# A change to a kernel

A Trainium2 kernel in raw Bass. Each change is traced through the code before it is run; then its result is given, and at the end why.

## The inputs

From the reference program:

~~~python
D_MODEL = 1024
BATCH = 1
SEQ = 1024
DEPTH = 1
DEC_BATCH = 8
DEC_SEQ = 1
PAST_LEN = 1024
PAGE_SIZE = 128
HEAD_DIM = 64
N_HEADS = 8
N_KV_HEADS = 2
GQA_GROUP = N_HEADS // N_KV_HEADS
WINDOW = 128
D_ATTN = N_HEADS * HEAD_DIM
D_KV = N_KV_HEADS * HEAD_DIM
D_LRU = 256
N_LRU_BLOCKS = 4
LRU_BLOCK = D_LRU // N_LRU_BLOCKS
LRU_CONV = 4
LRU_C = 8.0
D_SC = 256
SC_CONV = 3
D_MIX = D_ATTN + D_LRU + D_SC
D_IN = D_ATTN + 2 * D_KV + 2 * D_LRU + 3 * D_SC
D_FF = 2816
FFN_CONV = 3
EPS = 1e-6
kernel_name = "hymba_style_swa_rglru_shortconv_decoder_step"
_drawn_inputs = setup_inputs
def setup_inputs(seed: int = 0) -> dict:
    key = jax.random.key(seed)
    ks = jax.random.split(key, 32)
    nrm = jax.random.normal
    f32 = jnp.float32
    win = min(WINDOW, PAST_LEN)
    u = jax.random.uniform(ks[20], (DEPTH, D_LRU), f32, 0.9, 0.999)
    s = u ** (1.0 / LRU_C)
    lam = jnp.log(s) - jnp.log1p(-s)
    return {
        "x_prompt": nrm(ks[0], (BATCH, SEQ, D_MODEL), f32),
        "x_sample": nrm(ks[1], (DEC_BATCH, DEC_SEQ, D_MODEL), f32),
        "cache_k": nrm(ks[2], (DEPTH, DEC_BATCH, win, N_KV_HEADS, HEAD_DIM), f32),
        "cache_v": nrm(ks[3], (DEPTH, DEC_BATCH, win, N_KV_HEADS, HEAD_DIM), f32),
        "state_rglru": 0.5 * nrm(ks[4], (DEPTH, DEC_BATCH, D_LRU), f32),
        "state_lru_conv": 0.5 * nrm(ks[5], (DEPTH, DEC_BATCH, LRU_CONV - 1, D_LRU), f32),
        "state_sconv": 0.5 * nrm(ks[6], (DEPTH, DEC_BATCH, SC_CONV - 1, D_SC), f32),
        "state_ffn_conv": 0.5 * nrm(ks[7], (DEPTH, DEC_BATCH, FFN_CONV - 1, 2 * D_FF), f32),
        "g_mix": 1.0 + 0.02 * nrm(ks[8], (DEPTH, D_MODEL), f32),
        "w_in": nrm(ks[9], (DEPTH, D_MODEL, D_IN), f32) * D_MODEL ** -0.5,
        "sinks": 0.5 * nrm(ks[10], (DEPTH, N_HEADS), f32),
        "lru_conv_w": nrm(ks[11], (DEPTH, LRU_CONV, D_LRU), f32) * LRU_CONV ** -0.5,
        "lru_conv_b": 0.01 * nrm(ks[12], (DEPTH, D_LRU), f32),
        "lru_wa": nrm(ks[13], (DEPTH, N_LRU_BLOCKS, LRU_BLOCK, LRU_BLOCK), f32) * LRU_BLOCK ** -0.5,
        "lru_ba": 0.01 * nrm(ks[14], (DEPTH, D_LRU), f32),
        "lru_wi": nrm(ks[15], (DEPTH, N_LRU_BLOCKS, LRU_BLOCK, LRU_BLOCK), f32) * LRU_BLOCK ** -0.5,
        "lru_bi": 0.01 * nrm(ks[16], (DEPTH, D_LRU), f32),
        "lru_lambda": lam,
        "sc_conv_w": nrm(ks[17], (DEPTH, SC_CONV, D_SC), f32) * SC_CONV ** -0.5,
        "g_out": 1.0 + 0.02 * nrm(ks[18], (DEPTH, D_MIX), f32),
        "w_out": nrm(ks[19], (DEPTH, D_MIX, D_MODEL), f32) * D_MIX ** -0.5,
        "g_ffn": 1.0 + 0.02 * nrm(ks[21], (DEPTH, D_MODEL), f32),
        "w_up": nrm(ks[22], (DEPTH, D_MODEL, 2 * D_FF), f32) * D_MODEL ** -0.5,
        "ffn_conv_w": nrm(ks[23], (DEPTH, FFN_CONV, 2 * D_FF), f32) * FFN_CONV ** -0.5,
        "w_down": nrm(ks[24], (DEPTH, D_FF, D_MODEL), f32) * D_FF ** -0.5,
        "g_final": 1.0 + 0.02 * nrm(ks[25], (D_MODEL,), f32),
    }
def setup_inputs(seed=0):
    import zlib
    import numpy as np
    out = dict(_drawn_inputs(seed))
    spreads = {}
    factors = {'sinks': 8.0,
     'lru_ba': 8.0,
     'lru_bi': 8.0,
     'g_out': 29.919,
     'g_final': 21.907,
     'g_ffn': 7.19}
    for name, (base, spread) in spreads.items():
        noise = np.random.default_rng([zlib.crc32(name.encode()), seed]).standard_normal(out[name].shape)
        drawn = base * np.exp(spread * noise) if base else spread * noise
        out[name] = __import__('jax').numpy.asarray(drawn.astype(out[name].dtype))
    for name, factor in factors.items():
        out[name] = (out[name] * factor).astype(out[name].dtype)
    return out
~~~

## The kernel

This version passes the check below. Parts that the changes do not touch are left out, as marked.

~~~python
from contextlib import ExitStack
import numpy as np
import concourse.bass as bass
from concourse import mybir
F32 = mybir.dt.float32
F32R = mybir.dt.float32r
ALU = mybir.AluOpType
ACT = mybir.ActivationFunctionType
P = 128
D = 1024
KD = D // P
SEQ = 1024
# ... lines 13 to 65 left out
    after, order = {}, []
# ... lines 67 to 73 left out
    for t in range(NT):
        put(27 + t, ("norm", "B", t), "A")
    for i in range(UNITS):
        if i == 9:
            put(("early", i), ("norm", "A", 0), "A")
        if i >= 2:
            put(("step", i), ("pv", i - 2), "V")
        if i in (0, 2, 3):
            put(("step", i), ("sample", i), "V")
        if i == 13:
            put(("late", i), ("norm", "C", 0), "A")
    put(OUT_JOB0, ("pv", UNITS - 2), "V")
    put(OUT_JOB0, ("norm", "A", 1), "A")
    put(OUT_JOB0 + 1, ("pv", UNITS - 1), "V")
    for o, name in ((3, "C1"), (5, "A2"), (8, "C2"), (11, "X0"), (16, "X1")):
        put(OUT_JOB0 + o, ("norm", name[0], int(name[1])), "A")
    put(("first", "c12"), ("norm", "X", 2), "A")
    return after, order
AFTER, ORDER = pe_tasks()
TASK = {name: n for n, (name, _) in enumerate(ORDER)}
SIDE = [name for name, _ in ORDER if name[0] == "sample" or name in (("norm", "A", 0), ("norm", "C", 0), ("norm", "A", 1))]
MAIN = [name for name, _ in ORDER if name not in SIDE]
SQ_STEPS = (("x", 0), ("x", 1), ("x", 2), ("B", 0), ("A", 0), ("C", 0), ("A", 1), ("C", 1), ("A", 2), ("C", 2))
def last_job(s):
    if s < 2:
        return FIRST_JOBS.index((s, NT - 1))
    if s < SB_SLOT0:
        return NT * (s + 1) - 1
    if s < Z_SLOTS:
        return OUT_JOB0 - 2 + s - SB_SLOT0
    return OUT_JOB0 + max(o for o in range(NT * KD) if out_slot(o) == s)
def out_block(o):
    t, i = divmod(o, KD)
    return KD - 1 - i if t == 1 else i
def out_slot(o):
    t, i = divmod(o, KD)
    return OUT_SLOT0 + (i, KD - 1 - i if i < HALF else KD + i - HALF, 3 * HALF - 1 - i if i < HALF else KD + i)[t]
def split_of(s):
    if s in (SPLIT, SPLIT + 1):
        return s
    if s in (SB_SLOT0, SB_SLOT0 + 1):
        return 2 + s - SB_SLOT0
    if OUT_SLOT0 <= s < FFN_SLOT0:
        return (1, 0, 2, 3, 1, 0, 2, 3, 3, 2, 0, 1, 1, 0, 2, 3)[s - OUT_SLOT0]
    if s >= FFN_SLOT0:
        return s % 4
    return s % SPLIT
def split_before(s):
# ... lines 122 to 128 stand in the diff
    "p1": ("a11", "b11", "A", True), "p2": ("a12", "b21", "A", False),
    "p6": ("S2", "D2", "B", True), "p7": ("S3", "D3", "B", False), "p4": ("a22", "D4", "B", False),
    "p5": ("S1", "D1", "C", True), "p3": ("S4", "b22", "C", False),
    "g1": ("a11", "t2a", "E", True), "g2": ("a12", "t2b", "E", False),
    "u1": ("a21", "t2a", "F", True), "u2": ("a22", "t2b", "F", False),
}
FIRST_PRODUCTS = {
    "c12": (("a11", "b12"), ("a12", "b22"), "C"), "c22": (("a21", "b12"), ("a22", "b22"), "D"),
    "c11": (("a11", "b11"), ("a12", "b21"), "A"), "c21": (("a21", "b11"), ("a22", "b21"), "B"),
    "g2": (("a11", "t2a"), ("a12", "t2b"), "E"), "u2": (("a21", "t2a"), ("a22", "t2b"), "F"),
}
# ... lines 140 to 146 stand in the diff
DVE_READS = ("V2", "V3", "c22", "c21", "c12")
def product_at(n, name):
    if n == 0:
        return FIRST_ORDER.index(name) + 1
    return len(FIRST_ORDER) + len(UP_ORDER) * (n - 1) + UP_ORDER.index(name) + 1
def parts_by(n):
    return len(FIRST_PARTS) + len(PARTS) * n
def part_at(n, name):
    if n == 0:
        return FIRST_PARTS.index(name) + 1
    return parts_by(n - 1) + (SECOND_PARTS if n == 1 else PARTS).index(name) + 1
def part_used(n, name):
    if n == 0:
        return max((product_at(0, p) for p, (*pairs, _) in FIRST_PRODUCTS.items() if name in dict(pairs)), default=0)
    return max(product_at(n, p) for p, (part, _, _, _) in PRODUCTS.items() if part == name)
def act_read(n, name):
    return FIRST_READS.index(name) + 1 if n == 0 else len(FIRST_READS) + len(ACT_READS) * (n - 1) + ACT_READS.index(name) + 1
def dve_read(n, name):
    return len(DVE_READS) * (n - 1) + DVE_READS.index(name) + 1
def sum_at(n, name):
    return len(SUMS) * (n - 1) + SUMS.index(name) + 1
S_PARTS = ("a11", "S1", "S2", "a12", "S3", "S4", "a22")
S_ORDER = ("p1", "p5", "p6", "p2", "p7", "p3", "p4")
S_READS = ("p5", "p6", "p2", "p7", "p3", "p4")
S_X = ("b11", "D1", "D2", "b21", "D3", "b22", "D4")
S_BANK = {"p1": 0, "p2": 0, "p6": 1, "p7": 1, "p4": 1, "p5": 2, "p3": 2}
X_ROW = {"b11": (0, 0), "D3": (0, 1), "b12": (0, 1), "t2a": (0, 2), "b21": (1, 0), "b22": (1, 1), "t2b": (1, 2), "D1": (2, 0), "D2": (2, 1), "D4": (2, 2)}
def phases(t_items, s_items):
    return [x for f in range(3) for x in [y for tp in T_PAIRS[f] for y in t_items(tp)] + [y for u in S_UNITS[f] for y in s_items(u)]]
def numbered(items):
    return {x: n + 1 for n, x in enumerate(items)}
def group_of(n):
    return n // 4
def t_place(tp):
    f = next(f for f in range(3) if tp in T_PAIRS[f])
    return f, tp - T_PAIRS[f][0]
def s_output(u, p):
    m1, m2 = 2 * (u % 4), 2 * (u % 4) + 1
    return {"p2": (m1, 0), "p6": (m1, 1), "p3": (m1, 1), "p5": (m2, 1), "p7": (m2, 1), "p4": (m2, 0)}[p]
LOADS = phases(lambda tp: [("T", tp, c) for c in range(2)], lambda u: [("S", u, c) for c in range(2)])
LOAD_AT = numbered(LOADS)
SPLITS = phases(lambda tp: [("T", tp, c) for c in range(2)], lambda u: [("S", u, p) for p in S_PARTS])
SPLIT_N = numbered(SPLITS)
def mid_tiles(tp):
    return (0, 1, 2) if tp == MID_PAIRS[-1] else (2, 0, 1)
def mid_banks(tp, t):
    return MID_BANKS[(3 * (tp - MID_PAIRS[0]) + mid_tiles(tp).index(t)) % 3]
def unit_rank(u):
# ... lines 195 to 204 left out
T_X = ("t2a", "t2b")
MID_X = (("b11", "b21"), ("b12", "b22"), T_X)
# ... lines 207 to 219 left out
def halves_of(split):
    kind, n, x = split
    if kind == "S":
        return (S_PARTS.index(x),)
# ... lines 224 to 248 left out
def square_n(u, p):
    return 4 * (u - LAST_S[0]) + ("p2", "p7", "p3", "p4").index(p)
# ... lines 251 to 288 left out
def build(nc, dram, outs):
    ctx = ExitStack()
    with ctx:
# ... lines 292 to 403 left out
        part_sum = [s_flat[:, i * HALF * P:(i + 1) * HALF * P] for i in range(len(SUMS))]
# ... lines 405 to 416 left out
        x_made = {"b11": (low, t0), "b21": (high, t0), "b12": (low, t1), "b22": (high, t1), "t2a": (low, t2), "t2b": (high, t2),
                  "D1": (low, t0), "D2": (high, t1), "D3": (low, t1), "D4": (high, t0)}
        x_home = {"b11": (low, t0), "b21": (high, t0), "b22": (high, t1), "b12": (low, t1), "D1": (low, t1), "t2a": (low, t2), "t2b": (high, t2)}
# ... lines 420 to 428 left out
        homes = (T_X + ("b11", "D1", "D3", "D2", "b21", "b22", "D4"), T_X + ("b11", "b21", "", "b12", "b22", "", ""),
                 T_X + ("b21", "D3", "b11", "b22", "D4", "D1", "D2"))
# ... lines 431 to 459 left out
        x_part_made, x_hi_ready, x_ready = sem("x_part_made"), sem("x_hi_ready"), sem("x_ready")
# ... lines 461 to 499 left out
        def unit_home(homes, u, part):
            h = S_PARTS.index(part)
            return homes[h // 2][:, (h % 2) * HALF * P:(h % 2) * HALF * P + chunks_of("S", u) * P]
        def unit_sum(u, part):
            return down_sum[SUMS.index(part)][:, 0:chunks_of("S", u) * P]
# ... lines 505 to 525 left out
        def _(sp):
# ... lines 527 to 538 left out
            def load_down(q):
# ... lines 540 to 542 left out
                else:
                    old, o, oc = LOADS[q - 4]
                    sp.wait_ge(down_lo, SPLIT_N[(old, o, oc) if old == "T" else ("S", o, ("a11", "a22")[oc])])
# ... lines 546 to 554 left out
            def store_pair(j):
                if j in MIXED:
                    sp.wait_ge(pair_ready, MIXED.index(j) + 1)
# ... lines 558 to 571 left out
            def load_item(n):
# ... lines 573 to 586 left out
                else:
                    sp.wait_ge(x_ready, len(X_PARTS))
# ... lines 589 to 708 left out
        def _(pool):
# ... lines 710 to 737 left out
            pool.wait_ge(x_ready, len(X_PARTS))
# ... lines 739 to 761 left out
        def _(act):
# ... lines 763 to 894 left out
            def x_part_hi(name):
                act.wait_ge(x_part_made, X_MADE.index(name) + 1)
                if name in ("b11", "b21"):
                    act.wait_ge(job_done, OUT_JOB0 + KD)
                elif name in ("b12", "b22"):
                    act.wait_ge(job_done, OUT_JOB0 + 2 * KD)
                elif name == "D1":
                    act.wait_ge(product_done, product_at(0, "c22"))
                elif name in ("t2a", "t2b"):
                    act.wait_ge(job_done, OUT_JOB0 + 3 * KD)
                nc.scalar.activation(x_hi[name], x_f[name], ACT.Copy).then_inc(x_hi_ready, 1)
            def part(n, name):
                if n == 0 or n == 1 and name in SUMS:
                    act.wait_ge(job_done, last_job(split_before(FFN_SLOT0 + PART_HOME.index(name) // 2)) + 1)
                else:
                    act.wait_ge(product_done, part_used(n - 1, name))
                if name in SUMS:
                    act.wait_ge(part_sum_ready, sum_at(n, name))
                    src = part_sum[SUMS.index(name)]
                else:
                    block, half_ = divmod(("a11", "a12", "a21", "a22").index(name), 2)
                    s = FFN_SLOT0 + 2 * n + block
                    act.wait_ge(raw_landed[raw_of(s)], landed_at(s))
                    src = raw_view[raw_of(s)][:, half_ * HALF * P:(half_ + 1) * HALF * P]
                nc.scalar.activation(part_hi[name], src, ACT.Copy).then_inc(part_hi_ready, 1)
# ... lines 920 to 946 left out
            root(("norm", "A", 1), rstd_a[1], HG * P)
            probs_t_copy(UNITS - 1)
            hi(OUT_SLOT0 + 3)
            for o in range(NT * KD):
                if o in SPLIT_OUT:
                    hi(OUT_SLOT0 + SPLIT_OUT[o])
                if o == 2:
                    square_c(1)
                    merged_ab(1)
                if o == 4:
                    square_c(2)
                if o == 3:
                    square_a(2)
                    root(("norm", "C", 1), rstd_c[1], 2 * P)
                if o == 5:
                    merged_c(1)
                    root(("norm", "A", 2), rstd_a[2], HG * P)
                if o == 8:
                    root(("norm", "C", 2), rstd_c[2], 2 * P)
                if o == 9:
                    merged_ab(2)
                if o == 11:
                    merged_c(2)
                if o == 12:
                    root(("norm", "X", 0), rstd[:, tile(0)], D)
                if o == 17:
                    root(("norm", "X", 1), rstd[:, tile(1)], D)
                for j in SQ_AT.get(o, ()):
                    x2_square(j)
                for name in {14: ("b11",), 15: ("b21",), 18: ("b12", "b22")}.get(o, ()):
                    x_part_hi(name)
                for name in {21: ("a12",), 22: ("a11",), 23: ("a21",)}.get(o, ()):
                    part(0, name)
                if o >= NT * KD - 2:
                    x_part_hi(("D2", "D3")[o - NT * KD + 2])
            x2_square(NT * KD - 1)
            part(0, "a22")
            def samples(pad):
                return pad[:, SEQ + 2:SEQ + 2 + 3 * NS].rearrange("p (b k) -> p b k", b=NS)
            def read_v1(n):
                act.wait_ge(product_done, product_at(n, "p1"))
                if n > 1:
                    act.wait_ge(read_by_dve, dve_read(n - 1, "c21"))
                nc.scalar.activation(v1, bank["A"], ACT.Copy).then_inc(read_by_act, 1)
            def read_c11(n):
                act.wait_ge(product_done, product_at(n, "p2"))
                act.wait_ge(conv_done, 2 * n)
                nc.scalar.activation(pad_g[:, 2:2 + TW], bank["A"], ACT.Copy).then_inc(read_by_act, 1)
# ... lines 995 to 1001 stand in the diff
                act.wait_ge(product_done, product_at(n, ("g2", "u2")[c]))
                if n:
                    act.wait_ge(conv_done, 2 * (n - 1) + (2, 1)[c])
                    act.wait_ge(state_out, 2 * (n - 1) + c + 1)
                pad, src = (pad_g, pad_u)[c], bank["EF"[c]]
                nc.scalar.activation(pad[:, 2 + 2 * TW:2 + SEQ], src[:, 0:LAST], ACT.Copy)
                nc.scalar.activation(samples(pad)[:, :, 2], src[:, LAST:], ACT.Copy).then_inc(read_by_act, 1)
            def tap(n, c):
                act.wait_ge(carried, 2 * n + c + 1)
                if n:
                    act.wait_ge(read_by_dve, dve_read(n, ("c12", "c21")[c]))
                act.wait_ge(read_by_act, act_read(n, ("g", "u")[c]))
                if n:
                    act.wait_ge(conv_done, 2 * (n - 1) + (2, 1)[c])
                k = 3 * (2 * n + c)
                nc.scalar.activation((tmp_g, tmp_u)[c], (pad_g, pad_u)[c][:, 0:YC], ACT.Copy,
                                     scale=ffn_cw[:, k:k + 1]).then_inc(tap_done, 1)
            def silu(n):
                act.wait_ge(conv_done, 2 * n + 2)
                nc.scalar.activation(y_g, y_g, ACT.Silu).then_inc(silu_done, 1)
            def t_hi(tp, c):
                e, s = t_entry(tp, c), down_slot("T", tp, c)
                act.wait_ge(raw_landed[raw_of(s)], landed_at(s))
                if tp < 2:
                    act.wait_ge(product_done, max(part_used(NF - 1, p) for p in PART_HOME[2 * e:2 * e + 2]))
                else:
                    act.wait_ge(down_done, HOME_FREE["T", tp, c])
                n = 2 * chunks_of("T", tp) * P
                nc.scalar.activation(split_hi[e][:, 0:n], raw_view[raw_of(s)][:, 0:n], ACT.Copy).then_inc(down_hi, 1)
            def s_hi(u, part):
                act.wait_ge(down_done, HOME_FREE["S", u, part])
                if part in SUMS:
                    act.wait_ge(down_sum_ready, len(SUMS) * unit_rank(u) + SUMS.index(part) + 1)
                    src = unit_sum(u, part)
                    nc.scalar.activation(unit_home(split_hi, u, part), src, ACT.Copy).then_inc(down_hi, 1)
                else:
                    s = down_slot("S", u, int(part[2]) - 1)
                    act.wait_ge(raw_landed[raw_of(s)], landed_at(s))
                    nc.scalar.activation(by_chunk(unit_home(split_hi, u, part)), unit_block(u, part), ACT.Copy).then_inc(down_hi, 1)
            def item_hi(n):
                item = X_ITEMS[n]
                g, name, _ = item
                act.wait_ge(act_landed[stage_of(n)], 16 * stage_uses(n))
                if g == 0:
                    act.wait_ge(product_done, product_at(NF - 1, {"t2a": "p1", "t2b": "p2", "b11": "p6", "D1": "p7", "D2": "p5", "b21": "u1",
                                                                  "D3": "p4", "b22": "u2", "D4": "p3"}[name]))
                elif g == 1 and name in T_X:
                    act.wait_ge(down_done, DONE_N["T", T_PAIRS[0][-1], "m1"])
                elif g == 1:
                    act.wait_ge(down_done, DONE_N["S", FIRST_S[-1], {"b11": "p1", "b21": "p5", "b12": "p6", "b22": "p2"}[name]])
                elif name in ("b11", "D1", "D2"):
                    act.wait_ge(down_done, DONE_N["S", FIRST_S[-1], {"b11": "p7", "D1": "p3", "D2": "p4"}[name]])
                else:
                    act.wait_ge(down_done, DONE_N["M", MID_PAIRS[-1], {"b21": 0, "D3": 0, "b22": 1, "D4": 1}.get(name, 2), 1])
                nc.scalar.activation(item_home(y_hi, item), item_stage(item), ACT.Copy).then_inc(act_hi_ready, 1)
            def preload(u):
                a, b, _ = S_BANKS[u % 2]
                act.wait_ge(down_done, DONE_N["S", u, "p1"])
                bank_wait(act, u, 1)
                nc.scalar.activation(down_ps[b], down_ps[a], ACT.Copy, scale=-1.0).then_inc(preloaded, 1)
            def mid_square(u, p):
                m, t = s_output(u, p)
                k = square_n(u, p)
                act.wait_ge(down_read, READ_N["S", u, p])
                if k < 2:
                    dst = total_sq[t]
                else:
                    if k >= 4:
                        act.wait_ge(fin_added, k - 3)
                    dst = square_ps[k % 2]
                nc.scalar.activation(dst, x_sb[:, m, tile(t)], ACT.Square).then_inc(fin_sq_ready, 1)
                act.wait_ge(fin_sq_ready, k + 1)
                nc.scalar.activation(x_sb[:, m, tile(t)], x_sb[:, m, tile(t)], ACT.Copy, scale=gain_fin[:, m:m + 1]).then_inc(fin_gain_done, 1)
            root(("norm", "X", 2), rstd[:, tile(2)], D)
# ... lines 1076 to 1092 stand in the diff
                for name in SECOND_PARTS[6:] if n == 1 else PARTS[7:]:
                    part(n, name)
                tap(n - 1, 0)
                read_v1(n)
                if more:
                    part(n + 1, "a11")
                silu(n - 1)
                read_c11(n)
                if more:
                    part(n + 1, "S2")
                else:
                    item_hi(0)
                    t_hi(0, 0)
                    item_hi(1)
                read_rest(n, 0)
                if more:
                    for name in ("a12", "S3", "S1", "a21"):
                        part(n + 1, name)
                else:
                    item_hi(2)
                    t_hi(0, 1)
                    item_hi(3)
                    t_hi(1, 0)
                read_rest(n, 1)
                if more:
                    part(n + 1, "a22")
                tap(n, 1)
            tap(NF - 1, 0)
            def store_last_pair():
                act.wait_ge(pair_ready, len(MIXED))
                act.dma_start(act_d[NG - 1, 0], act_f[0]).then_inc(act_stored, 16)
                act.dma_start(act_d[NG - 1, 1:3].rearrange("r p t -> p r t"), pair_buf.rearrange("p (r t) -> p r t", r=2)).then_inc(act_stored, 16)
            def t_copy(m):
                act.wait_ge(down_done, DONE_N["T", m // 2, ("m0", "m1")[m % 2]])
                act.wait_ge(state_out, 2 * NF)
                if m == 5:
                    act.wait_ge(act_stored, 32 * NG)
                nc.scalar.activation(x_sb[:, m, tile(2)], down_ps[DOWN_BANK[m]], ACT.Copy).then_inc(t_copied, 1)
            t_hi(1, 1)
            item_hi(4)
            item_hi(5)
            silu(NF - 1)
            t_hi(2, 0)
            item_hi(6)
            item_hi(7)
            t_hi(2, 1)
            store_last_pair()
            t_copy(0)
# ... lines 1141 to 1152 left out
            s_hi(0, "a11")
            s_hi(0, "S1")
            t_copy(5)
            s_hi(0, "S2")
            s_hi(0, "a12")
            item_hi(14)
            item_hi(15)
            s_hi(0, "S3")
            s_hi(0, "S4")
            t_copy(6)
            for f in range(2):
                fin = f == 1
                for u in S_UNITS[f]:
                    p = u - S_UNITS[f][0]
                    s_hi(u, "a22")
# ... lines 1168 to 1172 left out
                    if p == HALF - 1:
                        if not fin:
                            item = X_N[1, "b11", 0] - 1
# ... lines 1176 to 1193 left out
                    for part in ("a11", "S1", "S2", "a12"):
# ... lines 1195 to 1197 left out
                    if p in (1, 2):
                        item = X_N[1 + f, "t2a", 0] - 1 + 2 * (p - 1)
                        item_hi(item)
                        item_hi(item + 1)
                    s_hi(u + 1, "S3")
                    if fin:
                        mid_square(u, "p7")
                    s_hi(u + 1, "S4")
                    if fin:
                        mid_square(u, "p3")
                if not fin:
                    item, u = X_N[2, "b11", 0] - 1, LAST_S[0]
# ... lines 1210 to 1221 left out
                    for part in ("a11", "S1", "S2", "a12"):
# ... lines 1223 to 1225 left out
                    s_hi(u, "S3")
                    s_hi(u, "S4")
# ... lines 1228 to 1275 left out
        def _(dve):
            V = nc.vector
            link = Link(dve, v_link)
            def sq_tree(which, t, n, sq):
                dve.wait_ge(sq_ready, SQ_STEPS.index((which, t)) + 1)
# ... lines 1281 to 1479 left out
            for j in range(len(FIRST_JOBS), FILL_JOB0):
# ... lines 1481 to 1489 left out
                elif s in LG_SLOTS:
                    evac(j, g_in[LG_SLOTS.index(s)])
# ... lines 1492 to 1510 left out
                if j == 25:
                    dve.wait_ge(sq_ready, SQ_STEPS.index(("B", 0)) + 1)
# ... lines 1513 to 1525 left out
            def fill_evac(n):
                j = FILL_JOB0 + n
                s, t = z_job(j)
                if s in SC_SLOTS:
                    evac(j, c_out[SC_SLOTS.index(s)])
                else:
                    c = SU_SLOTS.index(s)
# ... lines 1533 to 1576 left out
            def x_norm(t, name):
                ks = range(HALF) if name in ("b11", "b12", "t2a") else range(HALF, KD)
# ... lines 1579 to 1583 left out
            def x_diff(name, a, b, op):
                dve.wait_ge(x_part_made, X_MADE.index(name))
                V.tensor_tensor(x_f[name], x_f[a], x_f[b], op).then_inc(x_part_made, 1)
            def x_part_lo(name):
                dve.wait_ge(x_hi_ready, X_PARTS.index(name) + 1)
                V.tensor_tensor(x_lo[name], x_f[name], f32(x_hi[name]), ALU.subtract).then_inc(x_ready, 1)
# ... lines 1590 to 1595 left out
            def raw_part(n, name):
                block, half_ = divmod(("a11", "a12", "a21", "a22").index(name), 2)
                return raw_view[raw_of(FFN_SLOT0 + 2 * n + block)][:, half_ * HALF * P:(half_ + 1) * HALF * P]
            def part_rest(n, name):
                dve.wait_ge(part_hi_ready, part_at(n, name))
                whole = part_sum[SUMS.index(name)] if name in SUMS else raw_part(n, name)
                V.tensor_tensor(part_lo[name], whole, f32(part_hi[name]), ALU.subtract).then_inc(part_lo_ready, 1)
# ... lines 1603 to 1645 left out
            for o in range(NT * KD):
# ... lines 1647 to 1652 left out
                if o == 17:
                    x_norm(1, "b12")
                if o == 18:
                    x_part_lo("b12")
# ... lines 1657 to 1691 left out
                if o == 13:
                    x_norm(0, "b11")
                if o == 14:
                    x_norm(0, "b21")
                if o == 15:
                    x_part_lo("b11")
                if o == 16:
                    x_part_lo("b21")
                    reciprocal(("norm", "X", 1), rstd[:, tile(1)])
                if o == 17:
                    x_norm(1, "b22")
                if o == 18:
                    x_part_lo("b22")
                if o == 19:
                    x_diff("D1", "b11", "b12", ALU.subtract)
                if o == 20:
                    x_diff("D3", "b12", "b22", ALU.subtract)
                    x_diff("D2", "b22", "D1", ALU.add)
                if o == 22:
                    part_rest(0, "a12")
                    part_rest(0, "a11")
            def part_add(n, name):
                a, b = {"S1": ("a21", "a22"), "S2": ("a11", "S1"), "S3": ("a11", "a21"), "S4": ("a12", "S2")}[name]
                if name == "S1":
                    for s in (FFN_SLOT0 + 2 * n, FFN_SLOT0 + 2 * n + 1):
                        dve.wait_ge(raw_landed[raw_of(s)], landed_at(s))
                if b in SUMS:
                    dve.wait_ge(part_sum_ready, sum_at(n, b))
                right = part_sum[SUMS.index(b)] if b in SUMS else raw_part(n, b)
                V.tensor_tensor(part_sum[SUMS.index(name)], raw_part(n, a), right, ALU.add).then_inc(part_sum_ready, 1)
# ... lines 1722 to 1766 left out
            def s_lo(u, part):
                dve.wait_ge(down_hi, SPLIT_N["S", u, part])
                hi_, lo_ = unit_home(split_hi, u, part), unit_home(split_lo, u, part)
                if part in SUMS:
# ... lines 1771 to 1773 left out
            def unit_sums(u):
# ... lines 1775 to 1777 left out
                if u:
                    dve.wait_ge(down_lo, SPLIT_N["S", FIRST_S[-1] if u == LAST_S[0] else u - 1, "S4"])
                else:
                    dve.wait_ge(act_stored, 32 * NG)
                n = len(SUMS) * unit_rank(u)
                for k, (name, a, b) in enumerate((("S1", "a21", "a22"), ("S2", "a11", "S1"), ("S3", "a11", "a21"), ("S4", "a12", "S2"))):
                    if b in SUMS:
                        dve.wait_ge(down_sum_ready, n + SUMS.index(b) + 1)
                    right = by_chunk(unit_sum(u, b)) if b in SUMS else unit_block(u, b)
# ... lines 1787 to 1801 left out
            def t_read(tp, i):
                m = 2 * (tp % 4) + i
                dve.wait_ge(down_done, DONE_N["T", tp, ("m0", "m1")[i]])
                dve.wait_ge(x2_joined, m + 1)
                y = x_sb[:, m, tile(2)]
                V.tensor_tensor(y, y, down_ps[T_BANKS[tp][i]], ALU.add).then_inc(down_read, 1)
            def join_x2(m):
                dve.wait_ge(x2_last_back, 32)
                y = x_sb[:, m, tile(2)]
                V.tensor_tensor(y, y, x2_stage[m // HALF][:, m % HALF, :], ALU.add).then_inc(x2_joined, 1)
            def mid_read(tp, t):
                for i in range(2):
                    m = 2 * (tp % 4) + i
                    dve.wait_ge(down_done, DONE_N["M", tp, t, i])
                    if t == 2:
                        dve.wait_ge(t_copied, m + 1)
                    y = x_sb[:, m, tile(t)]
                    V.tensor_tensor(y, y, down_ps[mid_banks(tp, t)[i]], ALU.add).then_inc(down_read, 1)
            def mid_add(u, p):
                k = square_n(u, p)
                if k < 2:
                    return
                total = total_sq[s_output(u, p)[1]]
                dve.wait_ge(fin_sq_ready, k + 1)
                if k > 2:
                    dve.wait_ge(fin_added, k - 2)
                V.tensor_tensor(total, total, square_ps[k % 2], ALU.add).then_inc(fin_added, 1)
            def last_add(m):
                g = next(g for g, ms in enumerate(FIN_GROUPS) if m in ms)
                k = m - g - 1
                dve.wait_ge(last_sq_ready, m + 1)
                if k:
                    dve.wait_ge(last_added, k)
                V.tensor_tensor(last_sq[g], last_sq[g], last_tmp[k % 2], ALU.add).then_inc(last_added, 1)
            def fin_reciprocal(n):
                t = (1, 0, 2)[n]
                dve.wait_ge(fin_root_done, n + 1)
                V.reciprocal(rstd[:, tile(t)], rstd[:, tile(t)]).then_inc(fin_rstd_ready, 1)
            def fin_scale(t, m, ready):
                V.tensor_tensor(x_sb[:, m:m + 2, tile(t)], x_sb[:, m:m + 2, tile(t)],
                                rstd[:, tile(t)].unsqueeze(1).broadcast_to([P, 2, TW]), ALU.mult).then_inc(ready, 1)
            part_rest(0, "a21")
            x2_add(NT * KD - 1)
            part_rest(0, "a22")
            x_diff("D4", "b21", "D2", ALU.subtract)
            x_part_lo("D2")
            x_part_lo("D3")
            reciprocal(("norm", "X", 2), rstd[:, tile(2)])
            x_norm(2, "t2a")
# ... lines 1851 to 1863 stand in the diff
                if n > 1:
                    read_c12(n - 1)
                tap_1(n - 1, 1)
                part_rest(n, "a21" if n == 1 else "a22")
                tap_2(n - 1, 1)
                tap_1(n - 1, 0)
                part_rest(n, "a22" if n == 1 else "S4")
                tap_2(n - 1, 0)
                read_v2(n)
                if more:
                    part_add(n + 1, "S1")
                    part_rest(n + 1, "a11")
                    part_add(n + 1, "S2")
                else:
                    item_lo(0)
                    t_lo(0, 0)
                act_mult(n - 1)
                read_v3(n)
                if more:
                    part_add(n + 1, "S3")
                    part_add(n + 1, "S4")
                    part_rest(n + 1, "S2")
                    part_rest(n + 1, "a12")
                else:
                    item_lo(1)
                    item_lo(2)
                read_c22(n)
                if more:
                    part_rest(n + 1, "S3")
                    part_rest(n + 1, "S1")
                else:
                    t_lo(0, 1)
                    item_lo(3)
                read_c21(n)
                if more:
                    part_rest(n + 1, "a21")
                else:
                    t_lo(1, 0)
                if n % 2 == 0 and n // 2 - 1 in MIXED:
                    pair_diffs(n // 2 - 1)
            read_c12(NF - 1)
            tap_1(NF - 1, 1)
            tap_2(NF - 1, 1)
            t_lo(1, 1)
            tap_1(NF - 1, 0)
            tap_2(NF - 1, 0)
            item_lo(4)
            item_lo(5)
# ... lines 1912 to 1926 left out
            s_lo(0, "a11")
            s_lo(0, "S1")
            s_lo(0, "S2")
            s_lo(0, "a12")
            item_lo(14)
            item_lo(15)
            s_lo(0, "S3")
            s_lo(0, "S4")
            for f in range(2):
                fin = f == 1
                for u in S_UNITS[f]:
# ... lines 1938 to 1940 left out
                    if u == 0:
                        s_lo(0, "a22")
                        item_lo(16)
                        item_lo(17)
                    else:
                        s_lo(u, "a22")
                    if fin and p:
                        mid_add(u - 1, "p3")
                    if p == HALF - 1:
# ... lines 1950 to 1954 left out
                        if not fin:
                            item = X_N[1, "b11", 0] - 1
# ... lines 1957 to 1976 left out
                    if p:
                        unit_sums(u + 1)
                        s_lo(u + 1, "a11")
                        s_read(u, "p5")
                        s_lo(u + 1, "S1")
# ... lines 1982 to 1984 left out
                        s_lo(u + 1, "S2")
                        s_read(u, "p2")
                        s_lo(u + 1, "a12")
                        s_read(u, "p7")
                    elif fin:
# ... lines 1990 to 1992 left out
                        s_lo(u + 1, "a11")
                        s_lo(u + 1, "S1")
                        s_read(u, "p2")
                        s_lo(u + 1, "S2")
                        s_read(u, "p7")
                        s_lo(u + 1, "a12")
                    else:
# ... lines 2000 to 2003 left out
                        s_lo(u + 1, "a11")
                        s_read(u, "p7")
                        s_lo(u + 1, "S1")
                        s_lo(u + 1, "S2")
                        s_lo(u + 1, "a12")
                    if p in (1, 2):
                        item = X_N[1 + f, "t2a", 0] - 1 + 2 * (p - 1)
                        item_lo(item)
                        item_lo(item + 1)
                    s_lo(u + 1, "S3")
# ... lines 2014 to 2016 left out
                    s_lo(u + 1, "S4")
# ... lines 2018 to 2020 left out
                if not fin:
                    item, u = X_N[2, "b11", 0] - 1, LAST_S[0]
# ... lines 2023 to 2044 left out
                    for part in ("a11", "S1", "S2", "a12"):
# ... lines 2046 to 2053 left out
                    s_lo(u, "S3")
                    s_lo(u, "S4")
# ... lines 2056 to 2095 left out
        def _(pe):
# ... lines 2097 to 2159 left out
            def task(name):
                same = SIDE if name in SIDE else MAIN
                n = same.index(name)
# ... lines 2163 to 2169 left out
                if kind == "norm":
# ... lines 2171 to 2174 left out
                    else:
                        pe.wait_ge(sq_sum_ready, SQ_STEPS.index((which, 0 if which == "B" else t)) + 1)
# ... lines 2177 to 2240 left out
            for j in range(FILL_JOB0):
# ... lines 2242 to 2245 left out
                if j in (10, 11, 19, 20):
                    gates(j // 16, (10, 11, 19, 20).index(j) % 2)
# ... lines 2248 to 2257 left out
                lo = FIRST_FILLS if i == 0 or early else 0
                if early:
                    fill(i, 0, lo)
                    for name in early:
                        task(name)
                fill(i, lo, FILLS)
                for name in AFTER.get(("step", i), []):
                    task(name)
                if i:
                    transposes(i - 1)
                for name in AFTER.get(("late", i), []):
                    task(name)
            for j in range(NT * KD):
                t, m = divmod(j, KD)
                s = out_slot(j)
                J = OUT_JOB0 + j
                pe.wait_ge(w_lo_ready, s + 1)
                pe.wait_ge(job_read, J - 1 if j < 2 else J - 2)
                if j == 2:
                    pe.wait_ge(read_a, read_at(("norm", "A", 1)))
                if m == 0:
                    pe.wait_ge(h_ready, X_SPLITS + 2 * t + 1)
                xs = lambda k: (h_hi[:, k, tile(t)], h_lo[:, k, tile(t)])
                out = job_ps[J % 3]
                at = 0
                for k in range(KD):
                    if m == 0 and k == 6:
                        pe.wait_ge(h_ready, X_SPLITS + 2 * t + 2)
                    wh, wl = wslot(s, k)
                    xh, xl = xs(k)
                    for a, b in ((wh, xh), (wh, xl), (wl, xh)):
                        ins = mm(out, a, b, start=(at == 0), stop=(at == 3 * KD - 1))
                        at += 1
                ins.then_inc(job_done, 1)
                for name in AFTER.get(J, []):
                    task(name)
                if j == 0:
                    transposes(UNITS - 1)
            def first_product(name):
                *pairs, to = FIRST_PRODUCTS[name]
                for c, (part, x) in enumerate(pairs):
                    pe.wait_ge(part_lo_ready, part_at(0, part))
                    pe.wait_ge(x_ready, X_PARTS.index(x) + 1)
                    for k in range(HALF):
                        cols = slice(k * P, (k + 1) * P)
                        wh, wl, xh, xl = part_hi[part][:, cols], part_lo[part][:, cols], x_hi[x][:, k, :], x_lo[x][:, k, :]
                        for p, (a, b) in enumerate(((wh, xh), (wh, xl), (wl, xh))):
                            ins = mm(bank[to], a, b, start=(c == k == p == 0), stop=(c == 1 and k == HALF - 1 and p == 2))
                ins.then_inc(product_done, 1)
# ... lines 2307 to 2313 stand in the diff
                    pe.wait_ge(read_by_dve, dve_read(n, {"p7": "V2", "p4": "V3", "p3": "c22"}[name]))
                if name in ("p1", "g1", "u1"):
                    pe.wait_ge(read_by_act, act_read(n - 1, {"p1": "c11", "g1": "g", "u1": "u"}[name]))
                if name in ("p6", "p5"):
                    before = {"p6": "c21", "p5": "c12"}[name]
                    if n == 1:
                        pe.wait_ge(read_by_act, act_read(0, before))
                    else:
                        pe.wait_ge(read_by_dve, dve_read(n - 1, before))
                for k in range(HALF):
                    cols = slice(k * P, (k + 1) * P)
                    wh, wl, xh, xl = part_hi[part][:, cols], part_lo[part][:, cols], x_hi[x][:, k, :], x_lo[x][:, k, :]
                    for p, (a, b) in enumerate(((wh, xh), (wh, xl), (wl, xh))):
                        ins = mm(bank[to], a, b, start=(fresh and k == p == 0),
                                 stop=(k == HALF - 1 and p == 2), skip_group_check=True)
                ins.then_inc(product_done, 1)
            def t_pair(tp, half_=None):
                n = chunks_of("T", tp)
                f, at = t_place(tp)
                for c in range(2) if half_ is None else (half_,):
                    pe.wait_ge(down_lo, SPLIT_N["T", tp, c])
                    if at == 0:
                        pe.wait_ge(act_split, X_N[group_of(tp), T_X[c], 1])
                    e = t_entry(tp, c)
                    for i in range(2):
                        if c == 0:
                            m = 2 * tp + i
                            if f:
                                pe.wait_ge(down_read, BANK_FREE["T", tp, i])
                                if tp == END_PAIRS[1]:
                                    pe.wait_ge(fin_added, 4 * len(LAST_S) - 2)
                            elif m in (3, 4, 6):
                                pe.wait_ge(read_by_act, act_read(NF - 1, {3: "c11", 4: "g", 6: "u"}[m]))
                            elif m in (5, 7):
                                pe.wait_ge(read_by_dve, dve_read(NF - 1, {5: "c21", 7: "c12"}[m]))
                        for k in range(n):
                            cols = slice((2 * k + i) * P, (2 * k + i + 1) * P)
                            wh, wl = split_hi[e][:, cols], split_lo[e][:, cols]
                            xh, xl = y_hi[group_of(tp)][T_X[c]][:, k, :], y_lo[group_of(tp)][T_X[c]][:, k, :]
                            for q, (a, b) in enumerate(((wh, xh), (wh, xl), (wl, xh))):
                                ins = mm(down_ps[T_BANKS[tp][i]], a, b, start=(c == k == q == 0), stop=(c == 1 and k == n - 1 and q == 2),
                                         skip_group_check=True)
                        if c == 1 or i == 1:
                            ins.then_inc(down_done, 1)
            def mid_pair(tp):
                n = chunks_of("T", tp)
                for t in mid_tiles(tp):
                    for c in range(2):
                        pe.wait_ge(down_lo, SPLIT_N["T", tp, c])
# ... lines 2363 to 2365 left out
                        for i in range(2):
                            if c == 0:
                                pe.wait_ge(down_read, BANK_FREE["M", tp, t, i])
                                if 3 * (tp - MID_PAIRS[0]) + mid_tiles(tp).index(t) == 1:
# ... lines 2370 to 2513 left out
~~~

## The check

Each version is built for the chip and then run in the instruction-level simulator with its race detector on. The run must end, and the outputs must be finite and agree with the reference within bounds. A version can fail by a data race, a semaphore race, a deadlock, NaN or inf, wrong values, a read of memory that it has not written, or a refusal by the build. The simulator fills memory that was never written with NaN and refuses most reads of bytes that still belong to an earlier tile. The race detector takes semaphore waits and drains, with what follows from them, as order. Queue order serves between TensorE's matmuls and transposes, except in the row-tile case below; on another engine it does not order a compute instruction's write after an earlier compute instruction's read, whatever the distance. It also counts as data races, when nothing orders them, two engines on one PSUM bank and 32-partition quadrant, reads included; two matmuls from different row tiles of one tiling mode into one bank and quadrant; and two Pool instructions in which different Q7 cores both read or both write the same 16 partitions, the cores being counted from each operand's start partition. A wait on an engine's compute instruction covers its earlier compute instructions. Most reads of SBUF or PSUM bytes last written under another tensor's name are refused, padding included.

## Change 1, to the kernel above

~~~diff
--- before.py
+++ after.py
@@ -122,7 +122,7 @@
     return max((r for r in range(s) if split_of(r) == split_of(s)), default=None)
 PARTS = ("a11", "S2", "a12", "S3", "S1", "a21", "a22", "S4")
 FIRST_PARTS = ("a12", "a11", "a21", "a22")
-SECOND_PARTS = ("S2", "S3", "S1", "S4", "a11", "a12", "a21", "a22")
+SECOND_PARTS = ("a11", "S2", "a12", "S3", "S1", "S4", "a21", "a22")
 PART_HOME = ("a11", "S2", "a12", "S3", "S1", "a21", "a22", "S4")
 SUMS = ("S1", "S2", "S3", "S4")
 PRODUCTS = {
@@ -140,7 +140,7 @@
 BANK = {"A": 3, "B": 4, "C": 5, "D": 1, "E": 6, "F": 0}
 FIRST_ORDER = ("c12", "c22", "c11", "c21", "g2", "u2")
 UP_ORDER = ("p1", "g1", "p6", "p2", "g2", "p7", "p5", "u1", "p4", "u2", "p3")
-X_PARTS = ("b11", "b21", "b12", "b22", "D2", "D3", "t2a", "t2b", "D4", "D1")
+X_PARTS = ("b11", "b21", "b12", "b22", "D2", "D3", "t2a", "t2b", "D1", "D4")
 X_MADE = ("b11", "b21", "b12", "b22", "D1", "D3", "D2", "D4", "t2a", "t2b")
 FIRST_READS = ("c22", "c21", "c12", "c11", "g", "u")
 ACT_READS = ("V1", "c11", "g", "u")
@@ -995,7 +995,7 @@
             def read_first(name):
                 act.wait_ge(product_done, product_at(0, name))
                 if name in ("c11", "c12"):
-                    act.wait_ge(x_ready, len(X_PARTS))
+                    act.wait_ge(x_ready, X_PARTS.index("D1") + 1)
                 pad, t = (pad_g, pad_u)[name[1] == "2"], int(name[2]) - 1
                 nc.scalar.activation(pad[:, 2 + t * TW:2 + (t + 1) * TW], bank[FIRST_PRODUCTS[name][2]], ACT.Copy).then_inc(read_by_act, 1)
             def read_rest(n, c):
@@ -1076,17 +1076,19 @@
             read_first("c22")
             x_part_hi("t2a")
             x_part_hi("t2b")
+            x_part_hi("D1")
             x_part_hi("D4")
-            x_part_hi("D1")
             read_first("c21")
-            for name in SECOND_PARTS[0:4]:
-                part(1, name)
             read_first("c12")
             read_first("c11")
-            for name in SECOND_PARTS[4:6]:
+            for name in ("a11", "S2", "a12"):
                 part(1, name)
             read_rest(0, 0)
+            for name in ("S3", "S1"):
+                part(1, name)
             read_rest(0, 1)
+            part(1, "S4")
+            act.wait_ge(x_ready, len(X_PARTS))
             tap(0, 1)
             for n in range(1, NF):
                 more = n < NF - 1
@@ -1851,13 +1853,16 @@
             x_norm(2, "t2b")
             x_part_lo("t2a")
             x_part_lo("t2b")
+            x_part_lo("D1")
+            part_add(1, "S1")
+            part_add(1, "S2")
+            part_rest(1, "a11")
+            part_rest(1, "S2")
+            part_rest(1, "a12")
+            part_add(1, "S3")
+            part_add(1, "S4")
             x_part_lo("D4")
-            x_part_lo("D1")
-            for name in SUMS:
-                part_add(1, name)
-            for name in SECOND_PARTS[0:4]:
-                part_rest(1, name)
-            for name in SECOND_PARTS[4:6]:
+            for name in ("S3", "S1", "S4"):
                 part_rest(1, name)
             for n in range(1, NF):
                 more = n < NF - 1
@@ -2307,7 +2312,7 @@
             def product(n, name):
                 part, x, to, fresh = PRODUCTS[name]
                 pe.wait_ge(part_lo_ready, part_at(n, part))
-                pe.wait_ge(x_ready, len(X_PARTS))
+                pe.wait_ge(x_ready, X_PARTS.index(x) + 1 if n == 1 else len(X_PARTS))
                 if name == "p2":
                     pe.wait_ge(read_by_act, act_read(n, "V1"))
                 if name in ("p7", "p4", "p3"):
~~~

### Trace

1. The diff, hunk by hunk.
- `SECOND_PARTS` becomes a11, S2, a12, S3, S1, S4, a21, a22. It numbers `part_hi_ready` and `part_lo_ready` for n = 1.
- `X_PARTS` ends D1, D4. It numbers `x_hi_ready` and `x_ready`.
- `read_first` for c11 and c12 waits for D1's count instead of all ten (ACT, writes `pad_g`).
- ACT sequence: D1 before D4, c12 and c11 read before any part of n = 1, parts interleaved with `read_rest`, and a full `x_ready` wait before `tap(0, 1)`.
- DVE sequence: D1's low part, sums S1 and S2, rests a11, S2, a12, sums S3 and S4, D4's low part, rests S3, S1, S4.
- PE `product`: for n = 1 the `x_ready` wait is per operand.

2. Numbering of the parts. `parts_by(0)` = 4, so for n = 1: a11 5, S2 6, a12 7, S3 8, S1 9, S4 10, a21 11, a22 12. ACT issues a11, S2, a12, S3, S1, S4, then `SECOND_PARTS[6:]` = a21, a22. DVE rests run in the same order, with `part_rest(n, "a21" if n == 1 else "a22")` and then a22. `parts_by(1)` is still 12, so n = 2 is unchanged. Both counters name the right instruction.

3. Numbering of x. b11 1, b21 2, b12 3, b22 4, D2 5, D3 6, t2a 7, t2b 8, D1 9, D4 10. ACT makes t2a, t2b, D1, D4. DVE makes t2a, t2b, D1, and later D4. `x_part_lo("D1")` waits for 9 and D4's for 10. These agree. `X_MADE` is untouched.

4. Does D1 overwrite b12 too early? Both have home (low, t1). `x_part_hi("D1")` keeps `product_done >= product_at(0, "c22")` = 2, which follows c12 and c22, the only readers of b12. D1's low part follows the hi count. Closed.

5. Could the new order deadlock? DVE's D1 low part needs only c22. ACT reads c21 (product 4), then c12 and c11 with `x_ready >= 9`, already reachable. `part(1, "a11")` waits for `part_used(0, "a11")` = 5 (g2 of n = 0), which needs t2a and t2b low parts, 7 and 8, made earlier on DVE. S2 needs sum 2, which DVE issues before its first rest. DVE rest a12 needs ACT's third part, again waiting for product 5. ACT then waits for g2 in `read_rest(0, 0)`, and for S3 on sum 3, which follows DVE's rest a12. `read_rest(0, 1)` needs u2 (6), whose parts a21 and a22 of n = 0 are long split. S4 needs sum 4. The new full wait needs D4's low part, which DVE issues before rest S3. No cycle appears.

6. PE, n = 1, by hand. p1: part 5, x 1, and ACT's read of c11 (4) for bank A. g1: part 5, x 7, ACT read g. p6: part 6, x 5, ACT read c21. p2: part 7, x 2. p7: part 8, x 6. p5: part 9, x 9, ACT read c12. u1: part 11, x 7, ACT read u. p4: part 12, x 10. p3: part 10, x 4. Each operand is covered by its own index, and n = 2 keeps the full count. Bank waits are unchanged, so no bank conflict enters.

7. Old p1 waited for a11 at count 9, which covered the S rests as well. Does anything lose that cover? `part_add(2, "S1")` writes `part_sum[S1]` after DVE's `part_rest(1, "S1")` read it, and queue order on DVE does not order a write after a read. Through p6, `read_v2(1)` now reaches only rest S2. In between stand `tap_1(0, 1)` and `tap_2(0, 1)`, a same-engine chain for which `link = Link(dve, v_link)` exists. The Trainium skill's Vector page says that AWS's compiler treats a same-engine read-after-write as needing a semaphore, and the race detector takes waits and drains as order, so that chain would wait on a DVE instruction later than rest S4, or drain after it, and cover it. The body of the taps is left out. ACT's reads of the sums are covered by rest a22 waiting for `part_hi_ready` 12. The suspicion closes on that basis.

8. Part homes. `part(1, "a11")` and a12 overwrite n = 0 operands after product 5, which covers c12, c11 and g2. Sum parts at n = 1 keep the `job_done` wait. The low writes follow the hi writes. Nothing moved ahead of its guard.

9. `pad_g` with the shorter wait. Does D4's low part still read bytes under `pad_g`? D1's source is (low, t0), D3's (low, t1), t2a's (low, t2), while D4's is (high, t0). Count 9 covers every low-half reader; only D4 remains. The allocation of `pad_g` is left out. `tap(0, 1)`, the first write to `tmp_u`, gets the full wait, and DVE taps follow `tap_done`. Pool and SP keep their full waits. The printed lines show no overlap.

10. Raw buffers. DVE now sums S3 = a11 + a21 and S4 = a12 + S2 after rest a12 (count 7), where formerly all sums preceded it. Does a reload of block 0's raw buffer wait only for count 7? For n >= 2 the printed order still puts the sums before rest a12, so a guard there would be safe. The guard for FFN loads is among the lines left out, so this stays open. The down-projection guard shows a style that relies on one low count, which makes this a real risk. A guard that counts `part_sum_ready` or the last part would close it.

11. Values. Sums read untouched raw data, products and their operands are the same, and accumulation order is that of `UP_ORDER`. S2 reads S1 behind `sum_at` 1, and S4 reads S2 behind 2. No arithmetic changes.

12. Weighing. Counters, homes, banks and the wait graph all close. The riskiest new accesses are the S3 and S4 reads of raw block 0 after rest a12, and ACT's `pad_g` writes before D4's low part. The second is supported by `X_PARTS.index("D1") + 1` covering all low-half sources. If either fails it is a data race, but no printed line shows one. The forecast is a pass with that reservation.

Verdict before the run: it passes the check (chance of passing: 66 in 100).

### Result

The version passed the check. It also gave the right result on a Trainium2 chip.

## Why change 1 passed

A near version deadlocked:

~~~text
DeadlockException: Deadlock detected!
simulate(): machine quiescent with 44 timeline(s) still parked — deadlock:
  core 0 I-1507: parked on SemWait { wait: SyncWait { sync_type: semaphore, id: 146, ant_name: Some("product_done"), wait_mode: sem_ge_imm, wait_value: Some(5), wait_reg: None }, receive_overhead_ns: 4 }
  core 0 I-200: parked on SemWait { wait: SyncWait { sync_type: semaphore, id: 145, ant_name: Some("part_lo_ready"), wait_mode: sem_ge_imm, wait_value: Some(12), wait_reg: None }, receive_overhead_ns: 0 }
[cut]
~~~

From that version to this one:

~~~diff
--- before.py
+++ after.py
@@ -141,5 +141,5 @@
 FIRST_ORDER = ("c12", "c22", "c11", "c21", "g2", "u2")
 UP_ORDER = ("p1", "g1", "p6", "p2", "g2", "p7", "p5", "u1", "p4", "u2", "p3")
-X_PARTS = ("b11", "b21", "b12", "b22", "D2", "D3", "t2a", "D1", "t2b", "D4")
+X_PARTS = ("b11", "b21", "b12", "b22", "D2", "D3", "t2a", "t2b", "D1", "D4")
 X_MADE = ("b11", "b21", "b12", "b22", "D1", "D3", "D2", "D4", "t2a", "t2b")
 FIRST_READS = ("c22", "c21", "c12", "c11", "g", "u")
@@ -1076,6 +1076,6 @@
             read_first("c22")
             x_part_hi("t2a")
+            x_part_hi("t2b")
             x_part_hi("D1")
-            x_part_hi("t2b")
             x_part_hi("D4")
             read_first("c21")
@@ -1853,9 +1853,9 @@
             x_norm(2, "t2b")
             x_part_lo("t2a")
+            x_part_lo("t2b")
             x_part_lo("D1")
             part_add(1, "S1")
             part_add(1, "S2")
             part_rest(1, "a11")
-            x_part_lo("t2b")
             part_rest(1, "S2")
             part_rest(1, "a12")
~~~

The place most easily broken is the first overwrite of `part_hi["a11"]` for n = 1. `part(1, "a11")` waits for `part_used(0, "a11")` = 5, the product g2. In `first_product`, g2 multiplies a12 by t2b and so waits for `x_ready` at t2b's count. By the code, t2b's low part must therefore precede `part_rest(1, "a11")` on DVE, which waits for `part_hi_ready` 5.

Here `x_part_lo("t2b")` stands before `x_part_lo("D1")` and the rests. t2b is x number 8, g2 can finish, and ACT goes on.

The near version had t2b as number 9 and issued its low part after `part_rest(1, "a11")`. DVE waited for ACT's hi part, ACT for product 5, PE for `x_ready` 9, and that increment lay behind DVE's own wait. The message prints `product_done` with value 5 for I-1507, likely `part(1, "a11")` on ACT. The `part_lo_ready` wait for 12, which is `part_at(1, "a22")`, is likely a follower. The DVE and PE waits are not in the printed part of the message.

The names in `X_PARTS` and the ACT hi order move together with the DVE order, so that each count still names its part.

The trace in hindsight. Step 5 decided it: a11 waits for g2, "which needs t2a and t2b low parts, 7 and 8, made earlier on DVE". That is the near version's cycle, closed, though step 12 ranked other accesses as riskiest.

Step 4 is false in "the only readers of b12": `x_part_lo("b12")` also reads `x_hi["b12"]`, though its `x_ready` increment precedes c12.

Step 5 is false in "D1 low part needs only c22": it waits for `x_hi_ready` 9, behind the t2a and t2b hi parts and their `job_done` waits.

Steps 7, 9 and 10 rested on left-out lines: the tap bodies, the place of `pad_g` and the raw reload guard. The clean run settles their doubts for the race detector; the correct chip result reports no harm there.

To carry over. When operand preparation is interleaved with the next round's splits, check that every operand of the last product that frees a buffer is issued before the first instruction on its engine that waits for that buffer's refill.
